# A change to a kernel

A Trainium2 kernel in Tile. Each change is traced through the code before it is run; then its result is given, and at the end why.

## The inputs

From the reference program:

~~~python
D_MODEL = 1024
BATCH = 1
SEQ = 2048
DEPTH = 2
HEAD_DIM = 64
GRID_W = 64
NQ_A = 4
NKV_A = 2
NQ_B = 4
NKV_B = 2
NH_C = 4
NQ_D = 4
NKV_D = 2
DIFF_DIM = HEAD_DIM // 2
BRANCH_W = 4 * HEAD_DIM
D_MIX = 4 * BRANCH_W
D_IN = (2 * NQ_A + 2 * NKV_A) * HEAD_DIM + (2 * NQ_B + 2 * NKV_B) * HEAD_DIM + 4 * NH_C * HEAD_DIM + (2 * NQ_D + 2 * NKV_D) * 2 * DIFF_DIM
Q_BLOCK = 128
WINDOW = 128
NA_KH = 8
NA_KW = 16
ROPE_THETA = 10000.0
EPS = 1e-6
NEG_INF = -1e30
kernel_name = "hybrid_parallel_heads_encoder"
_drawn_inputs = setup_inputs
def setup_inputs(seed: int = 0) -> dict:
    key = jax.random.key(seed)
    ks = jax.random.split(key, 14)
    f32 = jnp.float32
    nrm = lambda k, shp: jax.random.normal(k, shp, dtype=f32)
    return {
        "x": nrm(ks[0], (BATCH, SEQ, D_MODEL)),
        "norm_g": 1.0 + 0.02 * nrm(ks[1], (DEPTH, D_MODEL)),
        "w_in": nrm(ks[2], (DEPTH, D_MODEL, D_IN)) * D_MODEL ** -0.5,
        "w_out": nrm(ks[3], (DEPTH, D_MIX, D_MODEL)) * D_MIX ** -0.5,
        "qn_a": 1.0 + 0.02 * nrm(ks[4], (DEPTH, HEAD_DIM)),
        "kn_a": 1.0 + 0.02 * nrm(ks[5], (DEPTH, HEAD_DIM)),
        "sink_b": 0.5 * nrm(ks[6], (DEPTH, NQ_B)),
        "rpb_c": 0.1 * nrm(ks[7], (DEPTH, NH_C, 2 * NA_KH - 1, 2 * NA_KW - 1)),
        "lam_q1": 0.1 * nrm(ks[8], (DEPTH, DIFF_DIM)),
        "lam_k1": 0.1 * nrm(ks[9], (DEPTH, DIFF_DIM)),
        "lam_q2": 0.1 * nrm(ks[10], (DEPTH, DIFF_DIM)),
        "lam_k2": 0.1 * nrm(ks[11], (DEPTH, DIFF_DIM)),
        "subln_d": 1.0 + 0.02 * nrm(ks[12], (DEPTH, 2 * DIFF_DIM)),
        "final_g": 1.0 + 0.02 * nrm(ks[13], (D_MODEL,)),
    }
def setup_inputs(seed=0):
    import zlib
    import numpy as np
    out = dict(_drawn_inputs(seed))
    spreads = {}
    factors = {'norm_g': 4.137,
     'qn_a': 8.0,
     'kn_a': 8.0,
     'sink_b': 8.0,
     'rpb_c': 8.0,
     'lam_k1': 4.473,
     'subln_d': 8.0,
     'final_g': 2.742}
    for name, (base, spread) in spreads.items():
        noise = np.random.default_rng([zlib.crc32(name.encode()), seed]).standard_normal(out[name].shape)
        drawn = base * np.exp(spread * noise) if base else spread * noise
        out[name] = __import__('jax').numpy.asarray(drawn.astype(out[name].dtype))
    for name, factor in factors.items():
        out[name] = (out[name] * factor).astype(out[name].dtype)
    return out
~~~

## The kernel

This version passes the check below. Parts that the changes do not touch are left out, as marked.

~~~python
import math
from itertools import cycle
from contextlib import ExitStack
import numpy as np
import concourse.bass as bass
import concourse.tile as tile
from concourse import mybir
from concourse._compat import with_exitstack
from concourse.masks import make_identity
F32 = mybir.dt.float32
F32R = mybir.dt.float32r
ACTF = mybir.ActivationFunctionType
ALU = mybir.AluOpType
AX = mybir.AxisListType
PSUM = bass.MemoryType.PSUM
DRAM = bass.MemoryType.DRAM
S = 2048
D = 1024
DEPTH = 2
NT = S // 128
KD = D // 128
HALF = NT // 2
EPS = 1e-6
# ... lines 24 to 38 stand in the diff
OFF_A, OFF_B, OFF_C, OFF_D = 0, 768, 1536, 2560
def c_window(rg):
    if rg == 0:
        return 0, 9
# ... lines 43 to 45 left out
def rope_table():
    t = np.arange(S)
# ... lines 48 to 54 left out
    cc, sc = cs(t % 64, 32)
    cb, sb = cs(t, 64)
    cd, sd = cs(t, 32)
    return np.ascontiguousarray(np.concatenate([cr, cc, sr, sc, cb, sb, cd, sd], 1).astype(np.float32))
# ... lines 59 to 63 left out
def trunk_kernel(ctx, tc, x, norm_g, w_in, w_out, qn_a, kn_a, sink_b, rpb_c, lam_q1, lam_k1, lam_q2, lam_k2,
                 subln_d, final_g, rope, bmask, out, depth=DEPTH):
    nc = tc.nc
    V, A, G, PE = nc.vector, nc.scalar, nc.gpsimd, nc.tensor
    const = ctx.enter_context(tc.tile_pool(name="const", bufs=1, reuse_waits="tile"))
    lay = ctx.enter_context(tc.tile_pool(name="lay", bufs=1, reuse_waits="tile"))
    big = ctx.enter_context(tc.tile_pool(name="big", bufs=10, reuse_waits="tile"))
    big2 = ctx.enter_context(tc.tile_pool(name="big2", bufs=2, reuse_waits="tile"))
    dr = ctx.enter_context(tc.tile_pool(name="dr", bufs=1, space=DRAM))
    idr = const.tile([128, 128], F32R, name="idr")
    with tc.tile_pool(name="idp", bufs=1) as idp:
# ... lines 75 to 78 left out
    def transpose_raw(dst, src):
        PE.transpose(dst.bitcast(F32R), src, idr)
# ... lines 81 to 92 left out
    def rsqrt(pool, ss, n, inv, nm):
        me = pool.tile([128, n], F32, tag=nm + "me", name=nm + "me")
        V.tensor_scalar(me, ss, inv, EPS, op0=ALU.mult, op1=ALU.add)
        rs = pool.tile([128, n], F32, tag=nm + "rs", name=nm + "rs")
# ... lines 97 to 99 left out
    def build_rep(l, buf):
# ... lines 101 to 107 left out
        for c0, c1 in ((8, 32), (32, 57)):
            x0 = 32 - 8 * (c0 // 32) - c0 % 32
            r0 = rint[:, x0:x0 + 40]
            src = bass.AP(tensor=r0.tensor, offset=r0.offset, ap=[list(r0.ap[0]), [-1, c1 - c0], [1, 40]])
# ... lines 112 to 159 left out
    def out_proj(l, mx_d, mid=None):
        last = l == depth - 1
        with tc.tile_pool(name="ost", bufs=2, reuse_waits="tile") as ost, tc.tile_pool(name="xp", bufs=2, reuse_waits="tile") as xp, \
                tc.tile_pool(name="os", bufs=4, reuse_waits="tile") as osm, tc.tile_pool(name="ms", bufs=2, reuse_waits="tile") as msp, \
                tc.tile_pool(name="yps", bufs=4, space=PSUM, reuse_waits="tile") as yps:
# ... lines 165 to 215 left out
    wo_tiles, ms_first = [], []
# ... lines 217 to 228 left out
    for l in range(depth):
# ... lines 230 to 261 left out
        ks_d = {(g, b): dr.tile([128, 4, 256 if g == "C" else 128], F32, name=f"ks{g}{l}_{b}") for g in "ABC" for b in range(4)}
# ... lines 263 to 268 left out
        def load_w(wp, st, k, c0, w, act=False, s=None, wt=None):
            if s is None:
                s = st.tile([128, w], F32, tag="st", name="wst")
# ... lines 272 to 311 left out
        dv = dvx.enter_context(tc.tile_pool(name="dv", bufs=2, reuse_waits="tile"))
        with tc.tile_pool(name="wd", bufs=16, reuse_waits="tile") as wp, tc.tile_pool(name="st", bufs=3, reuse_waits="tile") as st:
# ... lines 314 to 325 left out
            p1 = ExitStack()
            xtp = p1.enter_context(tc.tile_pool(name="xt", bufs=2, reuse_waits="tile"))
            xh = p1.enter_context(tc.tile_pool(name="xh", bufs=2, reuse_waits="tile"))
            zp = p1.enter_context(tc.tile_pool(name="zd", bufs=2, reuse_waits="tile"))
            zps = p1.enter_context(tc.tile_pool(name="zps", bufs=4, space=PSUM, reuse_waits="tile"))
            tps = p1.enter_context(tc.tile_pool(name="tps", bufs=4, space=PSUM, reuse_waits="tile"))
            vd = big.tile([128, NT, 128], F32, tag="b", name="vd")
            for c in range(2):
                kd0.append(big2.tile([128, S], F32R, tag="b", name="kd0"))
# ... lines 335 to 349 left out
            def d_post(t, z1, z2):
                rs = rstd[l][:, t:t + 1]
                zq = zp.tile([128, 384], F32, tag="zq", name="zq")
                A.activation(zq, z1, ACTF.Copy, scale=rs)
                zg = zp.tile([128, 256], F32, tag="zg", name="zg")
                V.tensor_scalar(vd[:, t, :], z2[:, 0:128], rs, 0.0, op0=ALU.mult, op1=ALU.add)
                A.activation(zg, z2[:, 128:384], ACTF.Copy, scale=rs)
                gs = zp.tile([128, 2, 128], F32, tag="gs", name="gs")
                gate(zp, zg, gs.rearrange("p a b -> p (a b)"))
# ... lines 359 to 361 left out
                cos, sin = load_rope(zp, t, 256, 32)
                r1, r2 = rope_parts(zp, zq.rearrange("p (h w) -> p h w", h=12), 12, 32, 1, cos, sin)
                qk = zp.tile([128, 12, 32], F32, tag="qk", name="qk")
                G.tensor_tensor(qk, r1, r2, op=ALU.add)
                sp = zp.tile([128, 4, 4, 32], F32R, tag="sp", name="sp")
# ... lines 367 to 371 left out
            def d_stack(t, qk, sp):
                ts = slice(t * 128, (t + 1) * 128)
                p = tps.tile([128, 512], F32, tag="t", name="qT")
                for i in range(2):
                    PE.transpose(p[:, i * 128:(i + 1) * 128], qk[:, 4 * i:4 * i + 4, :].rearrange("p a b -> p (a b)"), idn)
                qt = zp.tile([128, 2, 2, 128], F32R, tag="qt", name="qt")
# ... lines 378 to 383 left out
                p = tps.tile([128, 512], F32, tag="t", name="kT")
# ... lines 385 to 388 left out
                k1 = zp.tile([128, 256], F32R, tag="k1", name="k1")
# ... lines 390 to 393 left out
            for t in range(NT):
                h = hs.pop(t)
                if t == WPT:
                    wb = big.tile([128, 4, 2, 256], F32R, tag="b", name="wb")
                    for k in range(4):
                        s = st.tile([128, 384], F32, tag="st", name="wst")
                        wpre.append(load_w(wp, st, k, OFF_A, 256, True, s[:, 0:256], wb[:, k]))
# ... lines 401 to 403 left out
                for c in range(2):
                    z = zps.tile([128, 384], F32, tag="z", name="z")
                    for k in range(KD):
                        for _ in in_proj_k(z, h, ws[c][k], k):
                            pass
                    zs.append(z)
                cur = d_post(t, *zs)
                if prev is not None:
# ... lines 412 to 414 left out
            p1.close()
        with tc.tile_pool(name="sm", bufs=6, reuse_waits="tile") as sm, \
                tc.tile_pool(name="ov", bufs=2, reuse_waits="tile") as ov, tc.tile_pool(name="pp", bufs=2, reuse_waits="tile") as pp, \
# ... lines 418 to 429 stand in the diff
            rr_a = lay.tile([128, NT, 4], F32, tag="rr_a", name="rr_a")
            nrr_a = lay.tile([128, NT, 4], F32, tag="nrr_a", name="nrr_a")
            def tick():
# ... lines 433 to 437 left out
            def flush():
                while later:
                    later.pop(0)[1]()
            def dense_scores(q_list, k_ap, scale, nscale, zacc, p):
                mx = sm.tile([128, 4], F32, tag="mx", name="mx")
                for j in range(4):
                    s = sps.tile([128, 512], F32, tag="s", name="S")
                    c = j * 512
                    for i, q in enumerate(q_list):
                        PE.matmul(s, lhsT=q, rhs=k_ap[:, c:c + 512], start=(i == 0), stop=(i == len(q_list) - 1))
                    V.tensor_scalar(p[:, c:c + 512], s, 1.0, None, op0=ALU.mult, op1=ALU.max, accum_out=mx[:, j:j + 1])
                    tick()
                    if j < 3:
                        yield
                nm = sm.tile([128, 1], F32, tag="nm", name="nm")
                jk = sm.tile([128, 4], F32, tag="jk", name="jk")
                V.tensor_scalar(jk, mx, nscale, None, op0=ALU.mult, op1=ALU.min, accum_out=nm)
                A.activation(p, p, ACTF.Exp, bias=nm, scale=scale, accum_out=zacc)
            def dense_front(u, i):
                p, c = u["p"], slice(i * 256, (i + 1) * 256)
                tp = next(tpool).tile([128, 512], F32, tag="t", name="PTp")
                for h in range(2):
# ... lines 460 to 466 stand in the diff
                    a = j % 2
                    PE.matmul(u["o"][a * 64:(a + 1) * 64, 0:256], lhsT=u["v"](0, j), rhs=u["p"][:, :, j * 128:(j + 1) * 128],
                              start=(n < 2), stop=(n >= NT - 2))
            def small_front(u, i):
# ... lines 471 to 483 stand in the diff
                    for h in range(2):
                        PE.matmul(u["o"][h * 64:(h + 1) * 64, u["oc"]:u["oc"] + 128], lhsT=u["v"](h, j),
                                  rhs=u["pt"][0:kw, (j * 2 + h) * 128:(j * 2 + h + 1) * 128], start=(j == 0), stop=(j == n - 1))
# ... lines 487 to 490 left out
            def finish2(gg, os, t, fb, o, fp=None, cm=None):
                tp = o if fp is None else fp()[:, 0:128]
                PE.transpose(tp, gg.rearrange("p a b -> p (a b)"), idn)
                if cm is None:
                    m = ov.tile([128, 128], F32, tag="m", name="mix")
                    V.tensor_tensor(m, tp, os, op=ALU.mult)
                    nc.sync.dma_start(out=mx_d[t][:, fb, :], in_=m)
                else:
                    rg, ch = divmod(t, 2)
                    if ch == 0:
                        cm[fb] = cm["pool"].tile([128, 4, 2, 32], F32, tag=f"mc{fb}", name="mixc")
                    m = cm[fb]
                    V.tensor_tensor(m[:, :, ch, :], tp.rearrange("p (r c) -> p r c", r=4), os.rearrange("p (r c) -> p r c", r=4), op=ALU.mult)
                    if ch == 1:
                        for k in range(2):
                            nc.sync.dma_start(out=mx_d[2 * rg + k][:, fb, :], in_=m[:, 2 * k:2 * k + 2, :, :].rearrange("p r x c -> p (r x c)"))
            def take_o(u):
                os = ov.tile([128, 128], F32, tag="os", name="os", bufs=4)
                o = u["o"]
                if u["par"]:
# ... lines 511 to 514 left out
                else:
                    A.copy(os, o[:, u["oc"]:u["oc"] + 128])
                return os
            def fin_plain(u):
                os = take_o(u)
                gg = finish(u["g"], u["rz"])
                for _ in range(u["fd"]):
                    yield
                finish2(gg, os, u["t"], u["fb"], u["o"][:, 256 + u["oc"]:384 + u["oc"]], None, u.get("cm"))
            def fin_d(u):
# ... lines 525 to 532 stand in the diff
                s2 = sm.tile([128, 2], F32, tag="s2", name="s2")
                V.tensor_tensor(s2, tp[:, 0:2], rz2, op=ALU.mult)
                V.tensor_tensor(s2, s2, rz2, op=ALU.mult)
# ... lines 536 to 544 stand in the diff
                V.reciprocal(rz, zt)
                V.tensor_scalar(rz, rz, 0.5, 0.0, op0=ALU.mult, op1=ALU.add)
                return rz
            def load_gate(g, t, i):
                gt = ov.tile([128, 128], F32, tag="gt", name="gt", bufs=7)
                if g == "C":
                    rg, ch = divmod(t, 2)
                    src = bass.AP(tensor=gc_d.tensor, offset=gc_d.offset + (256 * rg + 32 * ch) * 256 + i * 128,
                                  ap=[[16384, 4], [256, 32], [1, 128]])
                    nc.sync.dma_start(out=gt, in_=src)
                else:
                    nc.sync.dma_start(out=gt, in_=(gd_d[t] if g == "D" else gs_d[g, t])[:, i, :])
                return gt
# ... lines 558 to 565 stand in the diff
                for g in groups:
                    ends.append((ends[-1] if ends else 0) + sum(u["ns"] for u in g))
                def s_all():
                    for g in groups:
                        for u in g:
                            for _ in u["s"](u):
                                cnt[0] += 1
                                yield
                sg = s_all()
                fa = 0.0
                def fillers(n):
                    nonlocal fa
# ... lines 578 to 580 left out
                    adv(fill, k)
# ... lines 582 to 585 left out
                def slot(target):
                    fin_all()
                    n = max(0, math.ceil(target - 1e-6) - cnt[0])
                    for _ in range(n):
                        next(sg, None)
                        fillers(f_rate / n)
                    if n == 0:
                        fillers(f_rate)
                while cnt[0] < ends[0]:
                    next(sg)
# ... lines 596 to 601 stand in the diff
                    while cnt[0] < ends[k]:
                        next(sg)
                    flush()
# ... lines 605 to 613 stand in the diff
                    flush()
                    for u in g:
                        u["get_o"](u)
                    for u in g:
                        u["back"](u)
                    for u in g:
                        fins.append(u["fin"](u))
                while fins:
                    fin_all()
                    fillers(f_rate)
            def own_o(u):
                u["o"] = ops.tile([128, 512], F32, tag="o", name="O")
            def d_scores(u):
                kv, t = u["kv"], u["t"]
                q = u["qp"].tile([128, 4, 128], F32R, tag="qd", name="qd")
                for c in range(2):
                    nc.sync.dma_start(out=q[c * 64:(c + 1) * 64, :, :].bitcast(F32).rearrange("p m q -> p (m q)"),
                                      in_=qd_d[t][kv].rearrange("a d m q -> (a d) (m q)"))
                u["g"] = load_gate("D", t, kv)
                u["p"] = pp.tile([128, 2, S], F32, tag="p", name="P")
                u["rz"] = sm.tile([128, 2], F32, tag="rz2", name="rz2")
                for g in range(2):
                    zt = sm.tile([128, 2], F32, tag="zt", name="zt")
                    p1 = u["p1"].tile([128, S], F32, tag="p1", name="P1")
                    for c in range(2):
                        yield from dense_scores([q[:, g * 2 + c, :]], u["k"](c), SC32, -SC32, zt[:, c:c + 1], p1 if c else u["p"][:, g, :])
                        if c == 0:
                            yield
                    def comb(p0=u["p"][:, g, :], p1=p1, zt=zt, g=g):
                        rz = sm.tile([128, 2], F32, tag="rz", name="rz")
                        V.reciprocal(rz, zt)
                        V.tensor_copy(u["rz"][:, g:g + 1], rz[:, 0:1])
                        cf = sm.tile([128, 1], F32, tag="cf", name="cf")
                        V.scalar_tensor_tensor(cf, zt[:, 0:1], nlam, rz[:, 1:2], op0=ALU.mult, op1=ALU.mult)
# ... lines 648 to 655 stand in the diff
                    ss = sm.tile([128, H], F32, tag="ss6", name="ss6")
                    V.tensor_reduce(ss, sq, axis=AX.X, op=ALU.add)
                    return rsqrt(sm, ss, H, 1.0 / 64, "a")
                def rope_ab(grp, t, z3):
                    if grp == "A":
                        cos, sin = load_rope(zp, t, 0, 64)
                        return rope_parts(zp, z3, z3.shape[1], 64, 2, cos, sin)
                    cos, sin = load_rope(zp, t, 128, 64)
                    return rope_parts(zp, z3, z3.shape[1], 64, 1, cos, sin)
                def q_chunk(grp, t, z):
                    rs = rstd[l][:, t:t + 1]
                    zq = zp.tile([128, 256], F32, tag="zq", name="zq")
# ... lines 668 to 674 left out
                    qs = zp.tile([128, 4, 64], F32, tag="qs", name="qs", bufs=3)
# ... lines 676 to 678 left out
                def q_store(grp, t, qs):
                    p = zps.tile([128, 256], F32, tag="z", name="qT")
                    for i in range(2):
                        PE.transpose(p[:, i * 128:(i + 1) * 128], qs[:, i * 128:(i + 1) * 128], idn)
                    qt = zp.tile([128, 2, 2, 128], F32R, tag="qt", name="qt")
# ... lines 684 to 689 left out
                def kv_chunk(grp, t, z):
                    rs = rstd[l][:, t:t + 1]
                    zq = zp.tile([128, 256], F32, tag="zq", name="zkv")
                    A.activation(zq, z, ACTF.Copy, scale=rs)
                    nc.sync.dma_start(out=vs_d[grp][:, t, :], in_=zq[:, 128:256])
                    ks = zp.tile([128, 2, 64], F32, tag="ks", name="ks")
# ... lines 696 to 703 left out
                def g_chunk(grp, t, z):
                    rs = rstd[l][:, t:t + 1]
                    zg = zp.tile([128, 256], F32, tag="zq", name="zg")
                    A.activation(zg, z, ACTF.Copy, scale=rs)
                    gs = zp.tile([128, 2, 128], F32, tag="gs", name="gs")
                    gate(zp, zg, gs.rearrange("p a b -> p (a b)"))
                    nc.sync.dma_start(out=gc_d[t * 128:(t + 1) * 128, :].rearrange("p (a b) -> p a b", a=2) if grp == "C" else gs_d[grp, t],
                                      in_=gs)
                def cq_chunk(grp, t, z):
                    rs = rstd[l][:, t:t + 1]
                    qs = zp.tile([128, 4, 64], F32, tag="qs", name="qs", bufs=3)
# ... lines 715 to 717 left out
                def qc_store(t, qs):
                    p = zps.tile([128, 256], F32, tag="z", name="qT")
                    for i in range(2):
                        PE.transpose(p[:, i * 128:(i + 1) * 128], qs[:, i * 128:(i + 1) * 128], idn)
                    if t % 2 == 0:
                        qcp[0] = zp.tile([128, 2, 2, 2, 4, 32], F32R, tag="qc", name="qc", bufs=1)
                    r0 = (t % 2) * 2
                    qt = qcp[0]
                    for x in range(2):
                        px = p.rearrange("p (k r x c) -> p x k r c", k=2, r=2, x=2)[:, x]
# ... lines 728 to 738 left out
                def cv_chunk(grp, t, z):
                    zv = zp.tile([128, 256], F32, tag="zq", name="zv")
# ... lines 741 to 745 left out
                for g, off in (("A", OFF_A), ("B", OFF_B)):
                    ab += [(g, off, q_chunk), (g, off + 256, kv_chunk), (g, off + 512, g_chunk)]
                cc = [("C", OFF_C, cq_chunk), ("C", OFF_C + 256, ck_chunk), ("C", OFF_C + 512, cv_chunk), ("C", OFF_C + 768, g_chunk)]
                order = [ab[0], cc[1], ab[1], cc[2], ab[3], cc[0], ab[4], ab[2], ab[5], cc[3]]
                plan = [(c, range(h * HALF, h * HALF + HALF)) for h in range(2) for c in order]
                pend_all = []
                def build_ka0():
                    k0 = big.tile([128, S], F32R, tag="b", name="kA0")
                    kt["A"] = [k0]
                    for b in range(8):
                        kl = zp.tile([128, 2, 64], F32R, tag="kl", name="kl0")
                        nc.sync.dma_start(out=kl.bitcast(F32), in_=ks_d["A", b // 2][:, (b % 2) * 2:(b % 2) * 2 + 2, 0:64])
                        yield
                        p = zps.tile([128, 256], F32, tag="z", name="kT0")
# ... lines 760 to 764 left out
                        yield
                side = build_ka0()
                def filler():
# ... lines 768 to 772 left out
                    pend = pend_all
# ... lines 774 to 776 left out
                    wcur = wpre + [load_w(wp, st, k, plan[0][0][1], 256) for k in range(len(wpre), KD)]
                    for i, ((grp, c0, post), tiles) in enumerate(plan):
                        nxt = plan[i + 1] if i + 1 < len(plan) else None
                        wnext = []
                        if i == 6:
                            build_rep(l, zp.tile([128, 256], F32, tag="qs", name="rbuf", bufs=3))
                        for n, t in enumerate(tiles):
                            lastt = n == len(tiles) - 1
                            if t not in resident:
                                h = big.tile([128, 2, D], F32R, tag="b", name="ht2")
# ... lines 787 to 789 left out
                            z = zps.tile([128, 256], F32, tag="z", name="z")
                            for k in range(KD):
                                for _ in in_proj_k(z, h, wcur[k], k):
                                    yield
                                if k == KQ and len(pend) > 1:
                                    pend.pop(0)()
                                if k == 2 and i >= KA0:
                                    next(side, None)
                                if lastt and nxt and len(wnext) < KD:
                                    wnext.append(load_w(wp, st, len(wnext), nxt[0][1], 256))
                                yield
                            pend.append(post(grp, t, z) or (lambda: None))
                            if nxt and t not in nxt[1]:
                                resident.pop(t)
                                m = nxt[1][n] if len(nxt[1]) == len(tiles) else None
                                if m is not None and m not in resident:
                                    h = big.tile([128, 2, D], F32R, tag="b", name="ht2")
                                    nc.sync.dma_start(out=h.bitcast(F32), in_=ht_d[l, m])
                                    resident[m] = h
                            progress[0] += 1
# ... lines 810 to 816 stand in the diff
                            if (kv, c) not in kds:
                                k_ = big2.tile([128, S], F32R, tag="b", name="kdt")
                                nc.sync.dma_start(out=k_.bitcast(F32), in_=kd_d[0][:, c, :])
# ... lines 820 to 839 stand in the diff
                vt[g] = v
            def load_vc(rg):
                w0, nr = c_window(rg)
                v = big.tile([128, 2, 4, 256], F32, tag="b", name="vc")
# ... lines 844 to 846 left out
            def k_load(ql, g, b):
                kls = []
                for pr in range(2 if g == "C" else 1):
                    kl = ql.tile([128, 4, 128], F32R, tag="kl", name="kl")
                    nc.sync.dma_start(out=kl.bitcast(F32), in_=ks_d[g, b][:, :, pr * 128:(pr + 1) * 128])
                    kls.append((pr, kl))
                return kls
            def k_build(g, b, kls):
                c = slice(b * 512, (b + 1) * 512)
                for pr, kl in kls:
                    p = tps.tile([128, 512], F32, tag="t", name="kT")
                    for i in range(4):
                        transpose_raw(p[:, i * 128:(i + 1) * 128], kl[:, i, :])
                    if g != "A":
                        k0 = kt[g][2 * pr]
                        A.copy(k0[0:64, c], p[0:64, :])
                        V.tensor_tensor(k0[64:128, c], p[0:64, :], k0[0:64, c].bitcast(F32), op=ALU.subtract)
                    k1 = kt[g][2 * pr + 1]
                    A.copy(k1[64:128, c], p[64:128, :])
                    V.tensor_tensor(k1[0:64, c], p[64:128, :], k1[64:128, c].bitcast(F32), op=ALU.subtract)
            def q_batch(qst, g, t, h0, n):
                x = "A" if g == "A" else "X"
                q = qst.tile([128, n * 256], F32R, tag="q" + x, name="q", bufs=3 if g == "A" else 2)
                for hh in range(2):
                    nc.sync.dma_start(out=q[hh * 64:(hh + 1) * 64, :].bitcast(F32),
                                      in_=qc_d[t // 2][:, t % 2].rearrange("d h k a q -> d (h k a q)") if g == "C" else
                                      qs_d[g, t][:, h0:h0 + n].rearrange("d m a q -> d (m a q)"))
                if g == "C":
                    qv = q.rearrange("p (h k a q) -> p h k a q", h=2, k=2, a=2)
                    return [[qv[:, m % 2, m // 2, a, :] for m in range(4)] for a in range(2)]
                qv = q.rearrange("p (m a q) -> p m a q", a=2, q=128)
                return [[qv[:, m, a, :] for m in range(n)] for a in range(2)]
            def a_scores(u):
                kv, t = u["kv"], u["t"]
                u["pre"]()
                qh, qlo = u["q"]()
                u["g"] = load_gate("A", t, kv)
                zt = sm.tile([128, 2], F32, tag="zt", name="zt")
                u["p"] = pp.tile([128, 2, S], F32, tag="p", name="P")
                for g in range(2):
                    yield from dense_scores([qh[g], qlo[g]], kt["A"][kv], rr_a[:, t, kv * 2 + g:kv * 2 + g + 1],
                                            nrr_a[:, t, kv * 2 + g:kv * 2 + g + 1], zt[:, g:g + 1], u["p"][:, g, :])
                    if g == 0:
                        yield
                u["rz"] = half_recip(zt)
                yield
            def b_scores(u):
                kv, t = u["kv"], u["t"]
                qh, qlo = u["q"]()
                u["g"] = load_gate("B", t, kv)
                j0, j1 = max(t - 1, 0), min(t + 2, NT)
# ... lines 898 to 904 stand in the diff
                    PE.matmul(s[:, 0:n], lhsT=qh[h], rhs=kt["B"][kv][:, j0 * 128:j1 * 128], start=True, stop=False)
                    PE.matmul(s[:, 0:n], lhsT=qlo[h], rhs=kt["B"][kv][:, j0 * 128:j1 * 128], start=False, stop=True)
                    V.tensor_tensor_reduce(out=p[:, g, 0:n], in0=s[:, 0:n], in1=bm[:, mo:mo + n], scale=1.0, scalar=-3e38,
                                           op0=ALU.add, op1=ALU.max, accum_out=mx[:, g:g + 1])
                    if g == 0:
                        yield
                nm = sm.tile([128, 2], F32, tag="nm2", name="nm2")
                V.scalar_tensor_tensor(nm, mx, -SC64, nsnk[:, kv * 2:kv * 2 + 2], op0=ALU.mult, op1=ALU.min)
                es = sm.tile([128, 2], F32, tag="es", name="es")
                V.tensor_tensor(es, snk[:, kv * 2:kv * 2 + 2], nm, op=ALU.add)
                A.activation(es, es, ACTF.Exp)
                zt = sm.tile([128, 2], F32, tag="ztb", name="ztb")
                for g in range(2):
                    A.activation(p[:, g, 0:n], p[:, g, 0:n], ACTF.Exp, bias=nm[:, g:g + 1], scale=SC64, accum_out=zt[:, g:g + 1])
# ... lines 919 to 922 left out
                u["v"] = lambda h, j: vt["B"][:, j0 + j, kv * 64:(kv + 1) * 64]
                yield
            def c_scores(u):
                pr, t = u["kv"], u["t"]
                rg, ch = divmod(t, 2)
                u["pre"]()
                qh, qlo = u["q"]()
                u["g"] = load_gate("C", t, pr)
                w0, nr = c_window(rg)
# ... lines 932 to 938 stand in the diff
                    s = sps.tile([128, 512], F32, tag="s", name="Sc")
                    for i, qq in enumerate((qh, qlo)):
                        PE.matmul(s[:, 0:n].rearrange("p (r c) -> p r c", c=40), lhsT=qq[h], rhs=kc, start=(i == 0), stop=(i == 1))
                    V.tensor_tensor_reduce(out=p[:, g, 0:n], in0=s[:, 0:n], in1=bias[:, h, :], scale=1.0, scalar=-3e38,
                                           op0=ALU.add, op1=ALU.max, accum_out=mx[:, g:g + 1])
                    if g == 0:
                        yield
                nm = sm.tile([128, 2], F32, tag="nm2", name="nm2")
                V.tensor_scalar(nm, mx, -SC64, 0.0, op0=ALU.mult, op1=ALU.add)
                zt = sm.tile([128, 2], F32, tag="ztb", name="ztb")
                for g in range(2):
                    A.activation(p[:, g, 0:n], p[:, g, 0:n], ACTF.Exp, bias=nm[:, g:g + 1], scale=SC64, accum_out=zt[:, g:g + 1])
                u["rz"] = half_recip(zt)
                u["ws"] = [p[:, g, :] for g in range(2)]
                u["n"], u["kw"] = nr // 3, 120
# ... lines 954 to 985 stand in the diff
                        builds.extend((g, b, [e]) for e in kls)
                    if t < NT:
                        g = "BC"[ps]
                        nk = None
                        if ps == 0 and t % 4 == 2 and t < 14:
                            nk = "B", t // 4 + 1
# ... lines 992 to 1007 stand in the diff
                            load_bias(l, edge[3], 7, 1)
                        if ps == 1 and t == 2:
                            bint[0] = big2.tile([128, 4, 512], F32, tag="b", name="bint0")[:, :, 0:480]
                            load_bias(l, bint[0], 3, 0)
                        if ps == 0 and t == 8:
                            edge[1] = bint[1][:, :, 0:360]
# ... lines 1014 to 1022 stand in the diff
                    rg, ch = divmod(t, 2)
                    if ch == 0 and pr == 0:
                        cc_["v"] = load_vc(rg)
# ... lines 1026 to 1054 stand in the diff
_INS = ['x', 'norm_g', 'w_in', 'w_out', 'qn_a', 'kn_a', 'sink_b', 'rpb_c', 'lam_q1', 'lam_k1', 'lam_q2', 'lam_k2',
        'subln_d', 'final_g', 'rope', 'bmask']
_OUTS = [((1, 2048, 1024), 'float32')]
def constants():
    return {"rope": rope_table(), "bmask": b_mask()}
def kernel(**inputs):
# ... lines 1061 to 1063 left out
    from concourse import mybir as _mybir
    from concourse.bass_utils import run_bass_kernel_spmd as _run
    inputs = dict(inputs, **constants())
    nc = _bacc.Bacc("TRN2", target_bir_lowering=False, num_devices=1)
    arrays, args = {}, []
    for name in _INS:
        a = _np.ascontiguousarray(inputs[name])
        arrays[f"in_{name}_dram"] = a
        args.append(nc.dram_tensor(f"in_{name}_dram", a.shape, _mybir.dt.from_np(a.dtype), kind="ExternalInput").ap())
    for i, (shape, dtype) in enumerate(_OUTS):
        dt = _mybir.dt.from_np(_np.dtype(dtype))
        args.append(nc.dram_tensor(f"out_{i}_dram", shape, dt, kind="ExternalOutput").ap())
# ... lines 1076 to 1080 left out
~~~

## The check

Each version is built for the chip and then run in the instruction-level simulator with its race detector on. The run must end, and the outputs must be finite and agree with the reference within bounds. A version can fail by a data race, a semaphore race, a deadlock, NaN or inf, wrong values, a read of memory that it has not written, or a refusal by the build. The simulator fills memory that was never written with NaN and refuses most reads of bytes that still belong to an earlier tile. Tile gives a tile its slot at its first write; tiles of one tag take their slots in the order in which the code first writes them, while other ready work may be reordered; a deadlock over slots is found when the kernel is built.

## Change 1, to the kernel above

~~~diff
--- before.py
+++ after.py
@@ -24,15 +24,11 @@
 GAP2 = 2
 GAP3 = 0
 KQ = 5
-EVB = 3
-EVC = 3
 MS0 = 2
 WPT = 13
 WOU = 360
 KA0 = 16
 FR2 = 12.2
-EV3 = 3
-EVA1 = 3
 SC64 = 64.0 ** -0.5
 SC32 = 32.0 ** -0.5
 NEG = -1e30
@@ -418,12 +414,10 @@
                 tc.tile_pool(name="sps", bufs=3, space=PSUM, reuse_waits="tile") as sps, tc.tile_pool(name="ops", bufs=1, space=PSUM, reuse_waits="tile") as ops, \
                 tc.tile_pool(name="tps2", bufs=2, space=PSUM, reuse_waits="tile") as tps:
             later = []
-            ev = [0]
             vt, kt = {}, {}
             tpool = cycle([tps])
-            def evac(dst, src, mode):
-                ev[0] += 1
-                if mode and ev[0] % mode == 0:
+            def evac(dst, src, on_v):
+                if on_v:
                     V.tensor_copy(dst, src)
                 else:
                     A.copy(dst, src)
@@ -460,7 +454,7 @@
                     for a in range(2):
                         j = i * 2 + a
                         PE.transpose(tp[:, (h * 2 + a) * 128:(h * 2 + a + 1) * 128], p[:, h, j * 128:(j + 1) * 128], idn)
-                evac(p[:, :, c], tp.rearrange("p (h k) -> p h k", h=2), u["ev"])
+                evac(p[:, :, c], tp.rearrange("p (h k) -> p h k", h=2), i in u["ev"])
             def dense_back(u):
                 js = range(NT) if u["fixed"] else range(NT - 1, -1, -1)
                 for n, j in enumerate(js):
@@ -471,13 +465,13 @@
                 ws, n, kw = u["ws"], u["n"], u.get("kw", 128)
                 js = [j for j in (2 * i, 2 * i + 1) if j < n]
                 if i == 0:
-                    u["pt"] = u["ptp"].tile([128, 1024], F32, tag="pt", name="PT")
+                    u["pt"] = X["pt"].tile([128, 1024], F32, tag="pt", name="PT")
                 tp = next(tpool).tile([128, 512], F32, tag="t", name="PTp")
                 for a, j in enumerate(js):
                     for h in range(2):
                         PE.transpose(tp[0:kw, (a * 2 + h) * 128:(a * 2 + h + 1) * 128], ws[h][:, j * kw:(j + 1) * kw], idn)
                 w = len(js) * 256
-                evac(u["pt"][0:kw, i * 512:i * 512 + w], tp[0:kw, 0:w], u["ev"])
+                evac(u["pt"][0:kw, i * 512:i * 512 + w], tp[0:kw, 0:w], i in u["ev"])
             def small_back(u):
                 n, kw = u["n"], u.get("kw", 128)
                 for j in range(n):
@@ -525,8 +519,8 @@
                 os = take_o(u)
                 sq = ov.tile([128, 128], F32, tag="sq", name="sq")
                 A.activation(sq, os, ACTF.Square)
-                yield
-                yield
+                for _ in range(u.get("f1", 2)):
+                    yield
                 tp = u["fp"]()
                 PE.matmul(tp[:, 0:2], lhsT=sq, rhs=bones, start=True, stop=True)
                 rz2 = u["rz"]
@@ -536,9 +530,8 @@
                 rr = rsqrt(sm, s2, 2, 1.0 / 64, "d")
                 V.tensor_tensor(rr, rr, rz2, op=ALU.mult)
                 gg = finish(u["g"], rr)
-                yield
-                yield
-                yield
+                for _ in range(u.get("f2", 3)):
+                    yield
                 finish2(gg, os, u["t"], u["fb"], u["o"], u["fp"])
             def half_recip(zt):
                 rz = sm.tile([128, 2], F32, tag="rzh", name="rzh")
@@ -558,8 +551,9 @@
             def adv(g, n):
                 for _ in range(n):
                     next(g, None)
-            def drive(groups, gap, fill, f_rate, extra=None):
+            def drive(groups, fill, f_rate, extra):
                 fins = []
+                k3 = len(units_d)
                 cnt = [0]
                 step = [0]
                 ends = []
@@ -596,6 +590,7 @@
                     fillers(f_rate / 2)
                 for k, g in enumerate(groups):
                     nf = sum(u["nv"] for u in g)
+                    gap = g[0].get("gap", 0)
                     more = ends[k + 1] - ends[k] if k + 1 < len(groups) else 0
                     for i in range(gap):
                         slot(ends[k] + more * (i + 1) / (nf + gap))
@@ -605,9 +600,10 @@
                     i = 0
                     for u in g:
                         for f in range(u["nv"]):
-                            if extra:
-                                extra(step[0])
-                            step[0] += 1
+                            if k >= k3 - 1:
+                                extra(step[0] if k >= k3 else f - 10)
+                            if k >= k3:
+                                step[0] += 1
                             u["front"](u, f)
                             i += 1
                             slot(ends[k] + more * (gap + i) / (nf + gap))
@@ -648,8 +644,12 @@
                         V.scalar_tensor_tensor(p0, p1, cf, p0, op0=ALU.mult, op1=ALU.add)
                     later.append([2, comb])
                     yield
-            with tc.tile_pool(name="st2", bufs=5, reuse_waits="tile") as st, tc.tile_pool(name="w2", bufs=10, reuse_waits="tile") as wp, \
-                    tc.tile_pool(name="z2", bufs=2, reuse_waits="tile") as zp, tc.tile_pool(name="zps2", bufs=2, space=PSUM, reuse_waits="tile") as zps:
+            if True:
+                ph2 = ExitStack()
+                st = ph2.enter_context(tc.tile_pool(name="st2", bufs=5, reuse_waits="tile"))
+                wp = ph2.enter_context(tc.tile_pool(name="w2", bufs=10, reuse_waits="tile"))
+                zp = ph2.enter_context(tc.tile_pool(name="z2", bufs=2, reuse_waits="tile"))
+                zps = ph2.enter_context(tc.tile_pool(name="zps2", bufs=2, space=PSUM, reuse_waits="tile"))
                 def sumsq_heads(z, rs, H):
                     sq = zp.tile([128, H, 64], F32, tag="sq4", name="sq4", bufs=1)
                     A.activation(sq.rearrange("p h w -> p (h w)"), z, ACTF.Square, scale=rs)
@@ -810,7 +810,8 @@
                         wcur = wnext
                 progress = [0]
                 fill = filler()
-                with tc.tile_pool(name="p1", bufs=1, reuse_waits="tile") as p1p:
+                p1p = ph2.enter_context(tc.tile_pool(name="p1", bufs=1, reuse_waits="tile"))
+                if True:
                     kds = {(0, 0): kd0[0], (0, 1): kd0[1]}
                     def get_kd(kv):
                         def f(c):
@@ -820,20 +821,14 @@
                                 kds[kv, c] = k_
                             return kds[kv, c]
                         return f
-                    units = [dict(kv=kv, t=t, k=get_kd(kv), qp=dv, s=d_scores, par=True, ns=16, nv=8, ev=0, fin=fin_d, fb=6 + kv,
-                                  p1=p1p, fixed=False, front=dense_front, back=dense_back, get_o=own_o,
+                    units = [dict(kv=kv, t=t, k=get_kd(kv), qp=dv, s=d_scores, par=True, ns=16, nv=8, ev=(), fin=fin_d, fb=6 + kv,
+                                  p1=p1p, fixed=False, gap=GAP2, front=dense_front, back=dense_back, get_o=own_o,
                                   v=lambda h, j, kv=kv: vd[:, j, kv * 64:(kv + 1) * 64]) for kv in range(2) for t in range(NT)]
                     for u in units:
                         u["fp"] = lambda: tps.tile([128, 512], F32, tag="t", name="fin")
                     for u in units[-2:]:
-                        u["fp"] = lambda: zps.tile([128, 256], F32, tag="z", name="fin")
-                    drive([[u] for u in units], GAP2, fill, FR2)
-                for _ in fill:
-                    pass
-                for f in pend_all:
-                    f()
-                for _ in side:
-                    pass
+                        u["f1"], u["f2"] = 3, 5
+                    units_d = [[u] for u in units]
             def load_v(g):
                 v = big2.tile([128, NT, 128], F32, tag="b", name=f"v{g}")
                 nc.sync.dma_start(out=v, in_=vs_d[g])
@@ -898,7 +893,7 @@
                 n = (j1 - j0) * 128
                 mo = 0 if t > 0 else 128
                 mx = sm.tile([128, 2], F32, tag="mxb", name="mxb")
-                p = u["pp"].tile([128, 2, 384], F32, tag="p", name="Pb")
+                p = X["px"].tile([128, 2, 384], F32, tag="p", name="Pb")
                 for g in range(2):
                     h = kv * 2 + g
                     s = sps.tile([128, 512], F32, tag="s", name="Sb")
@@ -932,7 +927,7 @@
                 n = nr * 40
                 bias, vc = u["bias"]()
                 mx = sm.tile([128, 2], F32, tag="mxb", name="mxb")
-                p = u["pp"].tile([128, 2, 480], F32, tag="p", name="Pc")
+                p = X["px"].tile([128, 2, 480], F32, tag="p", name="Pc")
                 for g in range(2):
                     h = pr * 2 + g
                     kc = kt["C"][h].rearrange("p (r c) -> p r c", c=64)[:, w0:w0 + nr, 24 * ch:24 * ch + 40]
@@ -954,32 +949,46 @@
                 u["v"] = lambda h, j: vc[0:120, ch, j, (pr * 2 + h) * 64:(pr * 2 + h + 1) * 64]
                 yield
             def a_unit(kv, t, q, pre):
-                return dict(kv=kv, t=t, s=a_scores, par=True, ev=EVA1 if kv else EV3, ns=8, nv=8, fin=fin_plain, fb=kv, q=q, pre=pre,
+                return dict(kv=kv, t=t, s=a_scores, par=True, ev=(5, 6), ns=8, nv=8, fin=fin_plain, fb=kv, q=q, pre=pre,
                             front=dense_front, back=dense_back, get_o=own_o, oc=0, fixed=True, fd=4,
                             v=lambda h, j: vt["A"][:, j, kv * 64:(kv + 1) * 64])
             def pair_o(u):
                 if u["kv"] == 0:
-                    o_bc.append(ops2.tile([128, 512], F32, tag="o", name="Obc"))
+                    o_bc.append(X["ops2"].tile([128, 512], F32, tag="o", name="Obc"))
                 u["o"] = o_bc[-1]
             o_bc = []
-            def small_unit(sc, i, t, q, px, fb, ns, nv, bias=None, pre=lambda: None):
-                return dict(kv=i, t=t, s=sc, par=False, ev=EVC if sc is c_scores else EVB, ns=ns, nv=nv, fin=fin_plain, fb=fb, q=q, pp=px, bias=bias, pre=pre,
-                            front=small_front, back=small_back, get_o=pair_o, oc=128 * i, ptp=ptp, fd=5 + 2 * i)
-            with tc.tile_pool(name="qst", bufs=2, reuse_waits="tile") as qst, tc.tile_pool(name="ql", bufs=2, reuse_waits="tile") as ql, \
-                    tc.tile_pool(name="cb", bufs=1, reuse_waits="tile") as cb, tc.tile_pool(name="px", bufs=4, reuse_waits="tile") as px, \
-                    tc.tile_pool(name="pt", bufs=2, reuse_waits="tile") as ptp, \
-                    tc.tile_pool(name="ops2", bufs=1, space=PSUM, reuse_waits="tile") as ops2, \
-                    tc.tile_pool(name="tps3", bufs=1, space=PSUM, reuse_waits="tile") as tps3:
-                tpool = cycle([tps, tps, tps3])
+            def small_unit(sc, i, t, q, fb, ns, nv, bias=None, pre=lambda: None):
+                return dict(kv=i, t=t, s=sc, par=False, ev=(0, 1) if i else (), ns=ns, nv=nv, fin=fin_plain, fb=fb, q=q, bias=bias, pre=pre,
+                            front=small_front, back=small_back, get_o=pair_o, oc=128 * i, fd=5 + 2 * i)
+            X, ph3 = {}, ExitStack()
+            loaded, builds = [], []
+            bint = [None, None]
+            cc_, edge = {}, {}
+            cm, qq = {}, {}
+            def switch():
+                nonlocal tpool
+                for _ in fill:
+                    pass
+                for f in pend_all:
+                    f()
+                for _ in side:
+                    pass
+                flush()
+                ph2.close()
+                for nm, bufs in (("qst", 2), ("ql", 2), ("cb", 1), ("px", 4), ("pt", 2)):
+                    X[nm] = ph3.enter_context(tc.tile_pool(name=nm, bufs=bufs, reuse_waits="tile"))
+                for nm in ("ops2", "tps3"):
+                    X[nm] = ph3.enter_context(tc.tile_pool(name=nm, bufs=1, space=PSUM, reuse_waits="tile"))
+                ph3.enter_context(tc.manual_schedule(engines={mybir.EngineType.PE}))
+                tpool = cycle([tps, tps, X["tps3"]])
+                bint[1] = X["cb"].tile([128, 4, 480], F32, name="bint1")
+                cm["pool"] = X["cb"]
+                prep(0, 0)
+                kt["B"] = [big.tile([128, S], F32R, tag="b", name=f"kB{i}") for i in range(2)]
+                builds.extend(("B", 0, [e]) for e in k_load(X["ql"], "B", 0))
                 load_v("A")
-                kt["B"] = [big.tile([128, S], F32R, tag="b", name=f"kB{i}") for i in range(2)]
-                k_build("B", 0, k_load(ql, "B", 0))
                 load_v("B")
-                loaded, builds = [], []
-                bint = [None, cb.tile([128, 4, 480], F32, name="bint1")]
-                cc_, edge = {}, {}
-                cm = {"pool": cb}
-                qq = {}
+            if True:
                 def prep(ps, t):
                     while loaded:
                         g, b, kls = loaded.pop(0)
@@ -992,16 +1001,16 @@
                         if ps == 0 and t == 4:
                             kt["A"].append(big.tile([128, S], F32R, tag="b", name="kA1"))
                         if ps == 0 and 4 <= t < 8:
-                            loaded.append(("A", t - 4, k_load(ql, "A", t - 4)))
+                            loaded.append(("A", t - 4, k_load(X["ql"], "A", t - 4)))
                         if nk:
-                            loaded.append((*nk, k_load(ql, *nk)))
+                            loaded.append((*nk, k_load(X["ql"], *nk)))
                         if ps == 0 and t == 14:
-                            edge[0] = cb.tile([128, 4, 360], F32, tag="bedge", name="bedge")
+                            edge[0] = X["cb"].tile([128, 4, 360], F32, tag="bedge", name="bedge")
                             load_bias(l, edge[0], 0, 0)
                         if ps == 1 and t == 3:
                             load_bias(l, bint[1], 3, 1)
                         if ps == 1 and t == 8:
-                            edge[2] = cb.tile([128, 4, 360], F32, tag="bedge", name="bedge")
+                            edge[2] = X["cb"].tile([128, 4, 360], F32, tag="bedge", name="bedge")
                             load_bias(l, edge[2], 7, 0)
                         if ps == 1 and t == 14:
                             edge[3] = bint[0][:, :, 0:360]
@@ -1014,9 +1023,9 @@
                             load_bias(l, edge[1], 0, 1)
                             kt["C"] = [big.tile([128, S], F32R, tag="b", name=f"kC{i}") for i in range(4)]
                         if ps == 0 and t >= 12:
-                            loaded.append(("C", t - 12, k_load(ql, "C", t - 12)))
-                        qq["A", ps, t] = q_batch(qst, "A", t, 2 * ps, 2)
-                        qq[g, ps, t] = q_batch(qst, g, t, 0, 4)
+                            loaded.append(("C", t - 12, k_load(X["ql"], "C", t - 12)))
+                        qq["A", ps, t] = q_batch(X["qst"], "A", t, 2 * ps, 2)
+                        qq[g, ps, t] = q_batch(X["qst"], g, t, 0, 4)
                     elif ps == 0:
                         prep(1, 0)
                 def get_bias(t, pr):
@@ -1026,29 +1035,36 @@
                     if rg not in (0, 7):
                         return bint[ch], cc_["v"]
                     return edge[ch + (2 if rg else 0)], cc_["v"]
-                prep(0, 0)
                 units = []
                 for ps in range(2):
                     for t in range(NT):
                         units.append(a_unit(ps, t, lambda t=t, ps=ps: qq["A", ps, t], lambda t=t, ps=ps: prep(ps, t + 1)))
                         for i in range(2):
                             if ps == 0:
-                                units.append(small_unit(b_scores, i, t, lambda t=t: qq["B", 0, t], px, 2 + i, 2,
+                                units.append(small_unit(b_scores, i, t, lambda t=t: qq["B", 0, t], 2 + i, 2,
                                                         (min(t + 2, NT) - max(t - 1, 0) + 1) // 2))
                             else:
-                                units.append(small_unit(c_scores, i, t, lambda t=t: qq["C", 1, t], px, 4 + i, 2, 2,
+                                units.append(small_unit(c_scores, i, t, lambda t=t: qq["C", 1, t], 4 + i, 2, 2,
                                                         lambda t=t, i=i: get_bias(t, i)))
                                 units[-1]["cm"] = cm
+                def a_first(u):
+                    switch()
+                    for _ in range(3):
+                        yield
+                    yield from a_scores(u)
                 def ex3(step):
                     if builds and step % 3 == 1:
                         k_build(*builds.pop(0))
-                    if step == WOU:
+                    if step == WOU and not wo_tiles:
                         for k in range(KD):
                             if k == MS0:
                                 ms_first.append(load_split(mx_d[0].rearrange("p a b -> p (a b)"), dv, "qd"))
                             wo_tiles.append(load_split(w_out[l, k * 128:(k + 1) * 128, :], dv, "qd"))
-                with tc.manual_schedule(engines={mybir.EngineType.PE}):
-                    drive([units[i:i + 3] for i in range(0, len(units), 3)], GAP3, iter(()), 0, ex3)
+                first = units[0]
+                first["ns"] += 3
+                first["s"] = a_first
+                drive(units_d + [units[i:i + 3] for i in range(0, len(units), 3)], fill, FR2, ex3)
+                ph3.close()
         dvx.close()
         prev_mx = mx_d
     out_proj(depth - 1, prev_mx)
~~~

### Trace

1. The diff in order.
- Constants: `EVB`, `EVC`, `EV3`, `EVA1` go.
- `evac` takes a bool, from `i in u["ev"]`; the `ev` counter goes.
- `small_front` takes `pt` from `X["pt"]`.
- `fin_d` waits `f1`/`f2` calls, default 2/3.
- `drive` reads a gap per group; `extra` runs from group `k3 - 1`, with `f-10` there.
- `st2`, `w2`, `z2`, `zps2`, `p1` move to stack `ph2`. The last two D units use `tps` instead of `zps` for `fp`, with `f1, f2 = 3, 5`.
- The drains of `fill`, `pend_all`, `side` move into `switch`, which closes `ph2`, opens the `ph3` pools and the PE manual schedule, calls `prep(0, 0)`, makes `kB`, queues block 0 of B, and loads the V tiles.
- `px`, `ql`, `qst`, `cb`, `ops2` become `X[...]` lookups.
- The first A unit gets `a_first` and 3 more steps; one `drive` runs everything.

2. `evac`: D had mode 0, always `A.copy`; `i in ()` gives the same. A units use V for i = 5, 6; small units with kv 1 use V for i = 0, 1. A PSUM source into SBUF is legal for VectorE and ScalarE, as the Trainium skill's PSUM page lists. Either engine covers the same range, so only the engine changes.

3. When does `switch` run? `d_scores` yields 4×3 inside `dense_scores`, 2 for `c == 0` and 2 at the ends of g, which is 16 and equals `ns`. `all D` ends at 32×16 = 512. With k = 31, `gap` = 2, nf = 8, and `more` = 11 + 2 + 2 = 15. Slot 1 targets 512 + 1.5, so n = 2. The first `next(sg)` finishes D31's generator and enters `a_first`, which calls `switch()` and yields. So `switch` precedes every front of D31.

4. Could `switch` re-enter a running generator? It runs inside `next(sg)`, while `fillers` is a separate call afterwards, so `fill` is not executing. Draining it is legal, and later `adv(fill, k)` uses `next(g, None)` on an exhausted generator. That closes it, although f_rate is 12.2 in the later phase now.

5. Does anything use a `ph2` pool after the close? `p1` is read only by `comb`. D31's last `comb` is appended to `later` before its last yield, and `flush()` runs before `ph2.close()`. `zps` and `zp` serve the `post` closures and `build_ka0`, which the three loops exhaust before the close. The fins of D30 and D31 use `tps`, which is opened outside. `st` and `wp` serve `load_w` inside the filler only, on the printed lines. So no closed pool is written, and the tail fins no longer touch `zps`.

6. PSUM: `sps` 3 + `ops` 1 + `tps` 2 + `zps2` 2 = 8 banks. After the close, `ops2` 1 and `tps3` 1 replace `zps2`, again 8. `p1p` is the last pool on `ph2`, so the unwind is in stack order. The SBUF pools of the two phases are still never open together, so no new sum arises.

7. Who writes `kt["B"]` block 0 before it is read? `k_load` for B yields one pair, so `builds` gets one entry. In group 31 `extra` gets f−10: −10, −9, −8 …; −8 % 3 = 1 in Python, so f = 2 pops and runs `k_build("B", 0, [e])`. Four slots precede it (two gap, f = 0, 1), so cnt is 512 + 6. `b_scores` at t = 0 starts after A's 11 steps, at step 12, and reads columns 0:256 of block 0. The build is traced first, so Tile records a read after a write. At f = 5 `builds` is empty and the guard skips.

8. Does `prep(0, 0)` before `kt["B"]` matter? On the printed lines `loaded` is empty, nk is None, and it only makes the `qA` and `qX` batches. Lines 986 to 991 are partly hidden, but `kt["B"]` is read in `k_build`, which is reached through `builds`. `a_scores` then calls `prep(0, 1)` as before. `kt["A"]` exists because `side` was drained. `bint[1]` and `cm["pool"]` are set before any C unit.

9. Slots of `big` (10): `vd` now lives through D31's back, past the switch. With `kA0` and two `kB` that is 4, once the filler's `h` tiles are released. `kA1` comes at t = 4, and four `kC` at t = 8, long after `vd` is gone. `big2` has 2: `vA` and `vB` take the slots of the kv 1 `kdt` tiles, whose last readers are D31's score matmuls, all traced before the switch. No wait points at a later instruction.

10. Could the PE manual order deadlock now that D31 lies partly inside it? `pp` has 2 slots: D30, D31, then A0's P. A0's P is first written after D30's back, which ended group 30. `ops` has one slot: D31's O is written at the end of group 31, and `take_o` copies it at the first slot of group 32. `finish2` for D uses `fp()`, not O, so A0's O at the end of group 32 finds it free. `tps` tiles are each written, evacuated and dropped before two more are asked for on PE. D31's fin finishes at call 1 + 3 + 5 = 9; group 32 has nf = 8 + 1 + 1 = 10 slots. D30 has 10 slots in group 31. `gt` has 7: D31, A0 and two B, A1 and two B are seven at most.

11. Does the step count still reach `WOU`? From k = 32 steps count from 0: 32×8 + 2×30 + 2×2×16 = 380, above 360. Negative steps never equal 360. `not wo_tiles` skips only if a previous layer's list is left unconsumed. The hidden `out_proj` must have emptied it, since otherwise the old code would have appended a second set behind stale weights. The guard is thus neutral.

12. DRAM order: `ks_d["B", 0]`, `vs_d` and `qs_d` are written by filler chunks and the `pend_all` stores, all traced before `k_load`, `load_v` and `q_batch`. The Trainium skill says DMAs through one queue are not ordered without a completion wait; Tile's semaphores from tracked accesses supply that.

13. Names: `nonlocal tpool` binds the enclosing variable that both fronts read. `units_d` is bound before the call, and `X`, `prep` and `qq` are resolved at call time. The slices hold `first` by reference, so the added 3 is in `ends` and matches the three yields.

14. Weighing: no fault was followed to a failure. The riskiest new access is the read of `kt["B"]` block 0 by the first `b_scores`, closed by `builds.extend(...)` in `switch` together with `f - 10` giving −8 at f = 2, six steps before that read. The remaining doubt is the manual schedule opened mid-stream, whose slot waits all point backward. The forecast is a pass.

Verdict before the run: it passes the check (chance of passing: 80 in 100).

### Result

The version passed the check. It also gave the right result on a Trainium2 chip.

## Why change 1 passed

A near version read memory that it had not written, or went out of bounds:

~~~text
RuntimeError: Attempt to read data for sbuf tensor kB0_14902 (id: 2311) accessed memory that's potentially conflicting with
  - ht2_8021 (line 806, id: 1232)
~~~

From that version to this one:

~~~diff
--- before.py
+++ after.py
@@ -602,5 +602,5 @@
                         for f in range(u["nv"]):
                             if k >= k3 - 1:
-                                extra(step[0])
+                                extra(step[0] if k >= k3 else f - 10)
                             if k >= k3:
                                 step[0] += 1
~~~

The place most likely to break is the first block of `kt["B"]`. `switch` no longer builds it at once; it only queues it with `builds.extend(("B", 0, [e]) ...)`, and `ex3` pops an entry only when `step % 3 == 1`. The first `b_scores` reads columns 0:256 of it while group 31, the last D group, is still running its fronts.

In this version that group calls `extra(step[0] if k >= k3 else f - 10)`. At f = 2 the argument is -8, and -8 % 3 is 1, so `k_build` is issued with `cnt` at 518. The first `b_scores` matmul comes on the sixth `next(sg)` after that, the one that brings `cnt` to 524, in the slot after f = 5.

The near version passes `step[0]`, which is not raised while `k < k3`. It stays 0, 0 % 3 is 0, and nothing is popped; the first pop would be at step 1, in group 32, after the read. The message reports a read of `kB0` on bytes of an `ht2` tile, likely by that first matmul.

The rule is the checker's: most reads of bytes still owned by an earlier tile are refused, this one among them, as the message shows. The build's timing comes from the code.

The trace in hindsight. The forecast was right. Step 7 decided it: build at f = 2, `cnt` 518, before the read. It counts the same as the code, and the near version's message confirms that this line carries the case. Two details are false, and neither changes the verdict: step 8 calls lines 986 to 991 partly hidden, but all six are printed, and step 5 says `p1` is read only by `comb`, but the Exp in `dense_scores` reads it too, before the switch. The recounted figures hold: 16 yields per D unit, 512 at the switch, 15 for the next group, 8 PSUM banks in each phase, fin ending on call 9, 380 steps at the end. Step 11 rested on left-out lines, in `out_proj`, and step 4 on the printed part of `fillers`. The passing run settles the open doubt of step 14 about the PE manual schedule opened in the middle of the stream.

To carry over. When a change turns an immediate build of a tile into a queued one drained by a step counter, run the counter by hand over the group before the first reader and check that it takes the triggering value there.
